# A change to a kernel

A Trainium2 kernel in raw Bass. Each change is traced through the code before it is run; then its result is given, and at the end why.

## The inputs

From the reference program:

~~~python
D_MODEL = 1024
BATCH = 1
SEQ = 256
DEPTH = 2
N_EVEN = (DEPTH + 1) // 2
N_ODD = DEPTH // 2
HEAD_DIM = 64
ATT_HEADS = 8
ATT_WIDTH = ATT_HEADS * HEAD_DIM
DILATED_BRANCHES = ((128, 1), (512, 4), (2048, 16))
ATT_QBLOCK = 64
ROPE_THETA = 10000.0
SGU_GROUPS = 8
SGU_DIM = 64
SGU_WIDTH = SGU_GROUPS * SGU_DIM
SGU_CHUNK = 128
IN_WIDTH = 3 * ATT_WIDTH + 2 * SGU_WIDTH
MIX_WIDTH = ATT_WIDTH + SGU_WIDTH
S5_GROUP = 16
S5_GROUPS = D_MODEL // S5_GROUP
S5_STATE = 64
PEER_HEADS = 8
PEER_QDIM = 256
PEER_HALF = PEER_QDIM // 2
PEER_NKEYS = 128
PEER_EXPERTS = PEER_NKEYS * PEER_NKEYS
PEER_TOPK = 16
PEER_TBLOCK = 128
RMS_EPS = 1e-6
LN_EPS = 1e-5
kernel_name = 'hybrid_dilated_sgu_s5_peer'
_drawn_inputs = setup_inputs
def setup_inputs(seed: int = 0) -> dict:
    key = jax.random.key(seed)
    ks = iter(jax.random.split(key, 32))
    def nrm(shape, scale):
        return scale * jax.random.normal(next(ks), shape, jnp.float32)
    n = jnp.arange(S5_STATE, dtype=jnp.float32)
    return {
        'x': nrm((BATCH, SEQ, D_MODEL), 1.0),
        'norm_mix_g': 1.0 + nrm((DEPTH, D_MODEL), 0.02),
        'norm_ffn_g': 1.0 + nrm((DEPTH, D_MODEL), 0.02),
        'final_norm_g': 1.0 + nrm((D_MODEL,), 0.02),
        'mix_w_in': nrm((N_EVEN, D_MODEL, IN_WIDTH), D_MODEL ** -0.5),
        'sgu_norm_g': 1.0 + nrm((N_EVEN, SGU_GROUPS, SGU_DIM), 0.02),
        'sgu_w': nrm((N_EVEN, SGU_GROUPS, SGU_CHUNK, SGU_CHUNK), SGU_CHUNK ** -0.5),
        'sgu_b': 1.0 + nrm((N_EVEN, SGU_GROUPS, SGU_CHUNK), 0.02),
        'mix_w_out': nrm((N_EVEN, MIX_WIDTH, D_MODEL), MIX_WIDTH ** -0.5),
        's5_lambda_re': -0.5 + nrm((N_ODD, S5_GROUPS, S5_STATE), 0.01),
        's5_lambda_im': math.pi * n + nrm((N_ODD, S5_GROUPS, S5_STATE), 0.01),
        's5_b_re': nrm((N_ODD, S5_GROUPS, S5_STATE, S5_GROUP), (2 * S5_GROUP) ** -0.5),
        's5_b_im': nrm((N_ODD, S5_GROUPS, S5_STATE, S5_GROUP), (2 * S5_GROUP) ** -0.5),
        's5_c_re': nrm((N_ODD, S5_GROUPS, S5_GROUP, S5_STATE), S5_STATE ** -0.5),
        's5_c_im': nrm((N_ODD, S5_GROUPS, S5_GROUP, S5_STATE), S5_STATE ** -0.5),
        's5_d': nrm((N_ODD, D_MODEL), 1.0),
        's5_log_step': jax.random.uniform(next(ks), (N_ODD, S5_GROUPS), jnp.float32,
                                          minval=math.log(1e-3), maxval=math.log(1e-1)),
        'glu_w': nrm((N_ODD, D_MODEL, D_MODEL), D_MODEL ** -0.5),
        'glu_b': nrm((N_ODD, D_MODEL), 0.01),
        'peer_wq': nrm((DEPTH, D_MODEL, PEER_HEADS * PEER_QDIM), D_MODEL ** -0.5),
        'peer_subkeys': nrm((DEPTH, 2, PEER_NKEYS, PEER_HALF), PEER_HALF ** -0.5),
        'peer_u': nrm((DEPTH, PEER_EXPERTS, D_MODEL), D_MODEL ** -0.5),
        'peer_v': nrm((DEPTH, PEER_EXPERTS, D_MODEL), PEER_HEADS ** -0.5),
    }
def setup_inputs(seed=0):
    import zlib
    import numpy as np
    out = dict(_drawn_inputs(seed))
    spreads = {}
    factors = {'final_norm_g': 27.582,
     'sgu_norm_g': 8.797,
     's5_lambda_re': 200.0,
     'glu_b': 32.29,
     'sgu_b': 2.926,
     's5_lambda_im': 31.84,
     's5_b_re': 38.728,
     's5_b_im': 38.32,
     's5_c_re': 41.056,
     's5_c_im': 39.984,
     's5_log_step': 36.016,
     'norm_ffn_g': 2.69}
    for name, (base, spread) in spreads.items():
        noise = np.random.default_rng([zlib.crc32(name.encode()), seed]).standard_normal(out[name].shape)
        drawn = base * np.exp(spread * noise) if base else spread * noise
        out[name] = __import__('jax').numpy.asarray(drawn.astype(out[name].dtype))
    for name, factor in factors.items():
        out[name] = (out[name] * factor).astype(out[name].dtype)
    return out
~~~

## The kernel

This version passes the check below. Parts that the changes do not touch are left out, as marked.

~~~python
import math
from contextlib import ExitStack
import concourse.bass as bass
from concourse import mybir
ALU = mybir.AluOpType
ACT = mybir.ActivationFunctionType
AX = mybir.AxisListType
F32 = mybir.dt.float32
U32 = mybir.dt.uint32
P = 128
SEQ = 256
D = 1024
T = SEQ // P
KC = D // P
HEADS, HD = 8, 64
AW = HEADS * HD
BANK = 512
PH, NK, TOPK = 8, 128, 16
EXPERTS = NK * NK
GROUPS = 2 * T * PH
RING = 9
AHEAD = 16
PACE = 1
DIAGS = 16
S5_TILES = 32
RMS_EPS, LN_EPS = 1e-6, 1e-5
SCALE = HD ** -0.5
LOWEST = -3.0e38
ROUND = 12582912.0
TWO_PI_HI = 6.28125
TWO_PI_LO = 2 * math.pi - 6.28125
INV_TWO_PI = 1 / (2 * math.pi)
TURN = 6.2831845
PI_BELOW = 3.1415925
NORM_T = [0, 1, 0, 1, 0, 0, 1, 1, 0, 1]
MIX_NORMS = [0, 1, 4, 6]
FFN_NORMS = [2, 3, 5, 7, 8, 9]
FFN_VEC = [0, 0, 1, 1, 2, 2]
VEC_ROW = [1, 3, 4]
WOUT_USE = [0, 5]
GLU_USE = [12, 18]
Q_USE = {(0, 0): 2, (0, 1): 3, (0, 2): 4, (0, 3): 7, (1, 3): 8, (1, 0): 9, (1, 1): 10, (1, 2): 11,
         (2, 0): 14, (2, 1): 15, (2, 2): 16, (2, 3): 17, (3, 0): 20, (3, 1): 21, (3, 2): 22, (3, 3): 23}
SHARED_USE = 8
Q_ORDER = list(Q_USE)
Q_NORM = [2, 3, 5, 7]
Z_ORDER = [(0, 0), (0, 1), (0, 2), (0, 4), (0, 3), (1, 0), (1, 1), (1, 2), (1, 4), (1, 3)]
ROUTE = (("route_keys", 0), ("route_pairs", 2), ("route_best", 4), ("route_exp", 6), ("route_index", 6),
         ("route_gate", 8))
ROUTE_AT = {1: 0, 2: 16, 3: 26, 4: 40, 5: 50, 6: 72, 7: 80, 8: 88, 9: 96, 10: 104, 11: 112, 12: 120, 13: 134, 14: 150,
            15: 166, 16: 234, 17: 242, 18: 250, 19: 260, 20: 276, 21: 292, 22: 308, 23: 324, 24: 362, 25: 370, 26: 378,
            27: 400, 28: 416, 29: 432, 30: 448, 31: 464}
ROUTE_ALL = [(name, 0) for name, _ in ROUTE]
PRELUDE = [("norm_T", 0), ("hT_copy", 0), ("norm_sq", 0), ("norm_ms", 0), ("norm_sd", 0), ("norm_r", 0),
# ... lines 55 to 65 left out
def between():
    work = {n: {} for n in range(GROUPS)}
    def at(n, slot, *stages):
        work[n + slot // TOPK].setdefault(slot % TOPK, []).extend(stages)
    def query(n, slot, phase, b):
        at(n, slot, ("q_mm", phase, b, 0, 3))
        at(n, slot + 1, ("q_mm", phase, b, 3, 6))
        at(n, slot + 2, ("q_mm", phase, b, 6, 8))
        at(n, slot + 3, ("q_in", phase, b))
        at(n, slot + 4, ("q_turn", phase, b))
        at(n, slot + 6, ("q_copy", phase, b))
        at(n, slot + 7, ("q_score", phase, b))
        at(n, slot + 9, ("q_keep", phase, b))
    def norm(n, slot, m):
        for i, name in enumerate(("norm_sq", "norm_ms", "norm_sd", "norm_h", "norm_T", "hT_copy")):
            if m < 8 or i < 4:
                at(n, slot + i, (name, m))
    def mix_norm(n, slot, m):
        for i, name in enumerate(("norm_sq", "norm_ms", "norm_sd", "norm_r", "norm_d", "norm_T", "hT_copy")):
            at(n, slot + i, (name, m))
    def product(n, slot, name, *which):
        at(n, slot, (name, *which, 0, 3))
        at(n, slot + 1, (name, *which, 3, 6))
        at(n, slot + 2, (name, *which, 6, 8))
    def attention(n, slot, a):
        for i, name in enumerate(("att_scores", "att_max", "att_exp", "att_den", "att_pT", "att_pT_copy", "att_o")):
            at(n, slot + i, (name, a))
# ... lines 93 to 111 left out
    norm(3, 8, 3)
    query(3, 14, 0, 3)
    query(4, 4, 1, 3)
    for slot, *names in ((78, "s5_dt"), (79, "s5_th"), (80, "s5_dec"), (81, "s5_n"), (82, "s5_trig"), (84, "s5_k"),
                         (86, "s5_b0"), (90, "s5_b1"), (106, "s5_bT"), (108, "s5_bT_copy")):
        at(0, slot, (names[0],))
    query(0, 76, 1, 0)
    query(0, 84, 1, 1)
    query(0, 92, 1, 2)
    for t in range(T):
        g = PH * (t + 1)
        at(g, 2, ("y_sum", 2 + 2 * t))
# ... lines 124 to 157 left out
WORK = between()
LAST = [("y_sum", 7), ("norm_sq", 9), ("norm_ms", 9), ("norm_sd", 9), ("norm_h", 9)]
C_ID, C_CNT, C_NEG, C_COS, C_SIN, C_NSIN, C_IOTA, C_TIME, C_HPI, C_ONE = 0, 128, 512, 896, 960, 1024, 1088, 1104, 1232, 1233
C_ALL = 1361
def trunk(nc, x_in, vecs, cols_in, cst_in, w_in, sgu_g, sgu_wT, sgu_bT, w_out, s5_par, s5_b, s5_c, glu_w, wq, skT, uv_tab,
          out):
    with ExitStack() as ctx:
        def sb(name, shape, dt=F32):
            return ctx.enter_context(nc.sbuf_tensor(name, shape, dt))
        def sem(name):
            return ctx.enter_context(nc.semaphore(name))
        x = sb("x", [P, T, D])
        h = sb("h", [P, T, D])
        hTs = [sb(f"hT{t}", [P, KC, P]) for t in range(T)]
# ... lines 172 to 174 left out
        cols = sb("cols", [P, 3 * KC])
# ... lines 176 to 179 left out
        sq_warm = tiny[:, 14:15]
        rings = sb("rings", [P, 8 * 2 * D])
        wst = sb("wst", [P, 2, KC, BANK])
        mem = sb("mem", [P, 9472])
        dgs = sb("dgs", [P, KC * BANK])
        scr = sb("scr", [P, 2048])
        sgw = sb("sgw", [P, D])
        ps = ctx.enter_context(nc.psum_tensor("ps", [P, 8, BANK], F32))
        def four(bank):
            return ps[:, bank, :].rearrange("p (a s) -> p a s", a=4)
        ident = cst[:, C_ID:C_ID + P]
# ... lines 191 to 204 left out
        def part(start, size, pattern="p (a s) -> p a s", **dims):
            ap = mem[:, start:start + size]
            return ap.rearrange(pattern, **dims) if dims else ap
        akT, aqT = part(0, 1024, a=4), part(1024, 1024, a=4)
        vv, zu, zg = (part(2048 + 1024 * i, 1024, a=T) for i in range(3))
        E = [part(5120 + BANK * i, BANK) for i in range(2)]
        PT = [part(6144 + BANK * i, BANK) for i in range(2)]
        sg_tmp, sg_gain = (part(7168 + BANK * i, BANK) for i in range(2))
        rot_a, rot_b = (part(8448 + BANK * i, BANK) for i in range(2))
        negmax, den, rden = (sb(n, [P, 16]) for n in ("negmax", "den", "rden"))
        mu, var, lsd, lrs = (sb(n, [P, 8]) for n in ("mu", "var", "lsd", "lrs"))
        sgb = sb("sgb", [P, 8])
        ring = [rings[:, 2 * D * i:2 * D * (i + 1)] for i in range(8)] + [dgs[:, 2 * D:4 * D]]
        qs = part(8448, BANK)
        qT = part(8960, BANK, a=4)
        S = scr[:, :].rearrange("p (g k) -> p g k", g=PH)
        diag = dgs[:, 0:DIAGS * P].rearrange("p (s t) -> p s t", s=DIAGS)
        cand = sb("cand", [P, 512])
        cand_a, cand_b = cand[:, 0:256], cand[:, 256:512]
        key_b = cand_b.rearrange("p (a k) -> p a k", a=2)
# ... lines 225 to 230 left out
        idx = [sb(f"idx{i}", [P, TOPK], U32) for i in range(AHEAD)]
# ... lines 232 to 252 left out
        ld_id, ld_win0b, ld_cst, ld_sgu, ld_sk, ld_s5, ld_c, ld_b, st_out = (
            sem(n) for n in ("ld_id", "ld_win0b", "ld_cst", "ld_sgu", "ld_sk", "ld_s5", "ld_c", "ld_b", "st_out"))
        ld_win = [sem(f"ld_win{n}") for n in range(5)]
        ld_w = [sem(f"ld_w{i}") for i in range(2)]
        ld_vec, ld_col, ld_row = sem("ld_vec"), sem("ld_col"), sem("ld_row")
        got = [sem(f"got{b}") for b in range(RING)]
        r_ok, rd_ok, sn_done, dt5_ok, dd_ok = (sem(n) for n in ("r_ok", "rd_ok", "sn_done", "dt5_ok", "dd_ok"))
        sq_done, ms_done, sd_done, h_done, nT_done, hT_act, hT_dve, x_done, w_used = (sem(n) for n in (
            "sq_done", "ms_done", "sd_done", "h_done", "nT_done", "hT_act", "hT_dve", "x_done", "w_used"))
# ... lines 262 to 266 left out
        (qs_act, qt_done, qt_dve, s_done, s_act, idx_ok, cs_ok, exp_ok, share_ok, dot_ok, v_done, diag_ok) = (
            sem(n) for n in ("qs_act", "qt_done", "qt_dve", "s_done", "s_act", "idx_ok", "cs_ok", "exp_ok",
                             "share_ok", "dot_ok", "v_done", "diag_ok"))
# ... lines 270 to 276 left out
        def att_units(a):
            return (0, [(0, 4), (1, 4)]) if a == 0 else (1, [(4 * a - 4, 2), (4 * a - 3, 2)])
        def bc(ap, dims):
            at = dims.index(None)
            for _ in range(at):
                ap = ap.unsqueeze(1)
            for _ in range(len(dims) - 1 - at):
                ap = ap.unsqueeze(len(ap.shape))
            return ap.to_broadcast([ap.shape[0]] + [ap.shape[1 + at] if d is None else d for d in dims])
        def block_of(use):
            return use - (use >= SHARED_USE)
        def score_cols(p, b):
            c = 2 * (b if p == 0 else (b + 1) % 4)
            return slice(c, c + 2)
        def z_evacs(zi, on_dve):
            return sum((n < 2) == on_dve for _, n in Z_ORDER[:zi])
        @block.sync
        def _(sp):
            def load_vec(v):
                if v:
                    sp.wait_ge(h_done, 2 * v)
                r = VEC_ROW[v]
                sp.dma_start(vec[:, :], vecs[r:r + 1, :].to_broadcast([P, D])).then_inc(ld_vec, 16)
            def load_row(t):
                sp.wait_ge(tab_ok, KC * (t + 1))
                sp.dma_start(glu_row, vecs[6:7, :]).then_inc(ld_row, 16)
            blocks = []
            for m, ns in ((w_out, (0, 1)), (wq[0], (0, 1, 2)), (w_out, (0, 1)), (wq[0], (3, 0, 1, 2)), (glu_w, (0, 1)),
                          (wq[1], (0, 1, 2, 3)), (glu_w, (0, 1)), (wq[1], (0, 1, 2, 3))):
                blocks += [(m, n) for n in ns]
            def load_w(*which):
                for w in which:
                    if w >= 2:
                        last_use = w - 2 + (w - 2 >= SHARED_USE - 1)
                        sp.wait_ge(w_used, last_use + 1)
                    m, n = blocks[w]
                    m = m.rearrange("(k p) n -> p k n", p=P)
                    sp.dma_start(wst[:, w % 2, :, :], m[:, :, n * BANK:(n + 1) * BANK]).then_inc(ld_w[w % 2], 16)
            w_v = w_in.rearrange("(k p) n -> p k n", p=P)
            def load_win(n, k0=0, k1=KC):
                sem_ = ld_win0b if k0 else ld_win[n]
                sp.dma_start(win[n][:, k0:k1, :], w_v[:, k0:k1, n * BANK:(n + 1) * BANK]).then_inc(sem_, 16)
            sp.dma_start(x[:, 0, :], x_in[0:P, :]).then_inc(ld_x[0], 16)
            sp.dma_start(ident, cst_in[:, C_ID:C_ID + P]).then_inc(ld_id, 16)
            sp.dma_start(cols[:, :], cols_in).then_inc(ld_col, 16)
            load_win(0, 0, KC // 2)
            load_win(0, KC // 2, KC)
            load_win(1)
            sp.dma_start(cst[:, P:], cst_in[:, P:]).then_inc(ld_cst, 16)
            sp.dma_start(x[:, 1, :], x_in[P:2 * P, :]).then_inc(ld_x[1], 16)
            load_win(2)
            load_win(4)
            load_win(3)
            sp.dma_start(sgw[:, :], sgu_wT).then_inc(ld_sgu, 16)
            sp.dma_start(sg_gain, sgu_g.to_broadcast([P, AW])).then_inc(ld_sgu, 16)
            sp.dma_start(sgb[:, :], sgu_bT).then_inc(ld_sgu, 16)
            sp.dma_start(s5p[:, :], s5_par).then_inc(ld_s5, 16)
            load_w(0, 1)
            load_vec(0)
            sp.dma_start(sk[:, :, :, :], skT).then_inc(ld_sk, 16)
            load_w(2, 3, 4, 5, 6)
            sp.wait_ge(sp_done, T)
            sp.dma_start(c_raw, s5_c).then_inc(ld_c, 16)
            load_w(7)
            sp.wait_ge(mix_done, T)
            sp.dma_start(b_raw, s5_b).then_inc(ld_b, 16)
            load_w(8, 9, 10)
            load_vec(1)
            load_w(11, 12)
            load_row(0)
            load_w(13, 14, 15, 16, 17, 18)
            load_row(1)
            load_w(19, 20)
            load_vec(2)
            load_w(21, 22)
            for t in range(T):
                sp.wait_ge(h_done, 5 + t)
                sp.dma_start(out[t * P:(t + 1) * P, :], h[:, t, :]).then_inc(st_out, 16)
            sp.wait_ge(st_out, 16 * T)
        @block.gpsimd
        def _(pool):
            pool.wait_ge(ld_sgu, 48)
            sg3 = sgw[:, :].rearrange("p (h i) -> p h i", h=8)
            nc.gpsimd.affine_select(out=sg3, in_=sg3, pattern=[[0, 8], [1, P]], compare_op=ALU.is_ge, fill=0.0, base=0,
                                    channel_multiplier=-1).then_inc(sgm_ok, 1)
            for g in range(GROUPS * TOPK):
                n, s = g // TOPK, g % TOPK
                if s == 0:
                    pool.wait_ge(idx_ok, n + 1)
                if g < RING and g % 2 == 0:
                    pool.wait_ge(z_done, 6 + g // 2)
                if g >= RING:
                    pool.wait_ge(v_done, g - RING + 1)
                nc.gpsimd.indirect_dma_start(
                    out=ring[g % RING], out_offset=None, in_=uv_tab,
                    in_offset=bass.IndirectOffsetOnAxis(ap=idx[n % AHEAD][:, s:s + 1], axis=0)).then_inc(got[g % RING], 16)
        @block.scalar
        def _(act):
            A = nc.scalar
            def warm():
                A.activation(sq_warm, half_pi, ACT.Sqrt)
            def norm_sq(m):
                t = NORM_T[m]
                if m < 2:
                    act.wait_ge(ld_x[t], 16)
                else:
                    act.wait_ge(x_done, 2 * (m - 1))
                A.activation(h[:, t, :], x[:, t, :], ACT.Square, accum_out=ss[:, t:t + 1]).then_inc(sq_done, 1)
            def norm_sd(m):
                t = NORM_T[m]
                act.wait_ge(ms_done, m + 1)
                A.activation(sd[:, t:t + 1], ms[:, t:t + 1], ACT.Sqrt).then_inc(sd_done, 1)
            def norm_d(m):
                act.wait_ge(r_ok, MIX_NORMS.index(m) + 1)
                if m == 6:
                    act.wait_ge(yc_done, KC)
                A.activation(one_diag[:, :], ident, ACT.Copy, scale=rstd[:, NORM_T[m]:NORM_T[m] + 1]).then_inc(rd_ok, 1)
# ... lines 394 to 404 left out
            def z_out(zi):
                t, n = Z_ORDER[zi]
                if n >= 2:
                    act.wait_ge(z_done, zi + 1)
                    dst, fn = {2: (vv, ACT.Copy), 3: (zu, ACT.Gelu_apprx_tanh), 4: (zg, ACT.Gelu_apprx_tanh)}[n]
                    act.wait_ge(r_ok, t + 1)
                    A.activation(dst[:, t, :], ps[:, 4 + zi % 2, :], fn, scale=rstd[:, t:t + 1]).then_inc(z_act, 1)
            def s5_dt():
                act.wait_ge(ld_s5, 16)
                A.activation(dt_, log_step, ACT.Exp).then_inc(dt_ok, 1)
            def s5_dec():
                act.wait_ge(th_ok, 1)
                A.activation(dec, lrdt, ACT.Exp).then_inc(dec_ok, 1)
            def qkT_copy(t):
                act.wait_ge(qkT_done, 2 * t + 1)
                A.activation(aqT[:, :, t * P:(t + 1) * P], four(2), ACT.Copy).then_inc(qT_act, 1)
# ... lines 421 to 430 left out
            def att_pT_copy(a):
                for i in range(2):
                    act.wait_ge(pT_done, 2 * a + i + 1)
                    A.activation(PT[i], ps[:, 2 + i, :], ACT.Copy).then_inc(pT_act, 1)
            def sgu_sd(t):
                act.wait_ge(lnv_done, t + 1)
                A.activation(lsd[:, :], var[:, :], ACT.Sqrt).then_inc(lsd_done, 1)
            def mixT_copy(t):
                act.wait_ge(mT_done, 2 * t + 1)
                A.activation(hTs[t][:, 0:4, :], four(0), ACT.Copy).then_inc(mT_act, 1)
            def q_in(p, b):
                k = Q_ORDER.index((p, b))
                act.wait_ge(w_used, Q_USE[p, b] + 1)
                act.wait_ge(z_dve, 3 if k == 0 else 4)
                if k > 0:
                    act.wait_ge(qt_done, k)
                A.activation(qs, ps[:, 2, :], ACT.Copy).then_inc(qs_act, 1)
            def q_keep(p, b):
                k = Q_ORDER.index((p, b))
                act.wait_ge(s_done, k + 1)
                cols = score_cols(p, b)
                if p > 0:
                    last = cols.stop if p == 1 else PH * (p - 1) + 2 * b + 2
                    act.wait_ge(idx_ok, last)
                A.activation(S[:, cols, :], ps[:, 3, :].rearrange("p (a s) -> p a s", a=2),
                             ACT.Copy).then_inc(s_act, 1)
# ... lines 457 to 467 left out
            def s5_bT_copy():
                for b in range(4):
                    act.wait_ge(bT_done, b + 1)
                    A.activation(bT[:, 4 * b:4 * b + 4, :], four(b), ACT.Copy).then_inc(bT_act, 1)
            def s5_turns(t, c):
                if c == 0 and t == 1:
                    act.wait_ge(w_used, GLU_USE[0] + 2)
                for j in range(4):
                    A.activation(turns[:, j, :], time_row, ACT.Copy, scale=thp[:, 4 * c + j:4 * c + j + 1])
                act.drain()
                A.activation(whole, turns, ACT.Copy, bias=ROUND).then_inc(whole_ok, 1)
# ... lines 479 to 489 left out
            def s5_decay(t, c):
                ci = KC * t + c
                if ci == 0:
                    act.wait_ge(cz_zero, 3)
                else:
                    act.wait_ge(sn_done, ci)
                A.activation(decay[:, :, 1:P], dec[:, 4 * c:4 * c + 4].unsqueeze(2).to_broadcast([P, 4, P - 1]),
                             ACT.Copy).then_inc(dt5_ok, 1)
# ... lines 498 to 510 left out
            def s5_gelu(t, half):
                act.wait_ge(yc_done, KC * t + 4 * (half + 1))
                A.activation(hTs[t][:, 4 * half:4 * half + 4, :], four(4 + 2 * t + half),
                             ACT.Gelu_apprx_tanh).then_inc(g_ok, 1)
            def glu_sig(t, b):
                act.wait_ge(w_used, GLU_USE[t] + b + 1)
                A.activation(gate[:, b * BANK:(b + 1) * BANK], ps[:, 2 + b, :], ACT.Tanh, scale=0.5).then_inc(sig_ok, 1)
            def gate_exp(n):
                act.wait_ge(cs_ok, n + 1)
                if n >= 2:
                    act.wait_ge(share_ok, n - 1)
                A.activation(gexp[n % 2][:, :], cs[n % 2][:, :], ACT.Exp, bias=ncs[n % 2],
                             accum_out=gsum[n % 2]).then_inc(exp_ok, 1)
            def weights(g):
# ... lines 525 to 527 left out
                if g == 0:
                    act.wait_ge(z_done, len(Z_ORDER))
                if g % TOPK == 0:
                    act.wait_ge(share_ok, n + 1)
# ... lines 532 to 534 left out
                for c in cols:
                    A.activation(wgt[i][:, c], gel[i][:, c], ACT.Copy, scale=share[n % AHEAD][:, c])
                act.drain()
                for k, c in enumerate(cols):
                    A.activation(diag[:, (g + k) % DIAGS, :], ident, ACT.Copy, scale=wgt[i][:, c]).then_inc(diag_ok, 1)
            stage = dict(warm=warm, norm_sq=norm_sq, norm_sd=norm_sd, hT_copy=hT_copy, z_out=z_out, s5_dt=s5_dt, s5_dec=s5_dec,
                         s5_bT_copy=s5_bT_copy, qkT_copy=qkT_copy, att_exp=att_exp, att_pT_copy=att_pT_copy, sgu_sd=sgu_sd, mixT_copy=mixT_copy,
# ... lines 542 to 544 left out
            def run(stages):
                for name, *args in stages:
                    if name in stage:
                        stage[name](*args)
# ... lines 549 to 556 left out
        def _(pe):
            PE = nc.tensor
            moved = {}
            def banks_2_3():
                for what in moved:
                    pe.wait_ge(*moved[what])
            def wait_hT(m):
                pe.wait_ge(hT_act, m + 1)
                pe.wait_ge(hT_dve, m + 1)
            def turn(bank, src, done):
                for a in range(4):
                    ins = PE.transpose(ps[:, bank, a * P:(a + 1) * P], src[:, a * P:(a + 1) * P], ident)
                ins.then_inc(done, 1)
            def product(bank, lhs, rhs, done, k0=0, k1=KC, halves=False):
                for k in range(k0, k1):
                    if halves and k == KC // 2:
                        pe.wait_ge(ld_win0b, 16)
                    ins = PE.matmul(ps[:, bank, :], lhs[:, k, :], rhs[:, k, :], start=(k == 0), stop=(k == KC - 1))
                if k1 == KC:
                    ins.then_inc(done, 1)
            def stream(bank, t, use, k0=0, k1=KC):
                w = block_of(use)
                if k0 == 0:
                    pe.wait_ge(ld_w[w % 2], 16 * (w // 2 + 1))
                product(bank, hTs[t], wst[:, w % 2, :, :], w_used, k0, k1)
            def norm_T(m):
                t = NORM_T[m]
                if m == 0:
                    pe.wait_ge(ld_id, 16)
                if m == 1:
                    pe.wait_ge(p_done, 2)
                if m < 2:
                    pe.wait_ge(ld_x[t], 16)
                elif m in MIX_NORMS:
                    pe.wait_ge(rd_ok, MIX_NORMS.index(m) - 1)
                else:
                    pe.wait_ge(h_done, FFN_NORMS.index(m) + 1)
                for b in range(2):
                    if m < 2:
                        turn(b, x[:, t, b * BANK:(b + 1) * BANK], nT_done)
                    elif m in MIX_NORMS:
                        for a in range(4):
                            ins = PE.matmul(ps[:, b, a * P:(a + 1) * P], x[:, t, b * BANK + a * P:b * BANK + (a + 1) * P],
                                            one_diag[:, :], start=True, stop=True)
                        ins.then_inc(nT_done, 1)
                    else:
                        turn(b, h[:, t, b * BANK:(b + 1) * BANK], nT_done)
            def z(zi, k0, k1):
                t, n = Z_ORDER[zi]
                if k0 == 0:
                    wait_hT(t)
                    pe.wait_ge(ld_win[n], 16)
                if k0 == 0 and zi >= 2:
                    on_dve = Z_ORDER[zi - 2][1] < 2
                    pe.wait_ge(z_dve if on_dve else z_act, z_evacs(zi - 1, on_dve))
                product(4 + zi % 2, hTs[t], win[n], z_done, k0, k1, halves=(n == 0))
            def qk_turn(t):
                pe.wait_ge(z_dve, 2 * (t + 1))
                if t == 1:
                    pe.wait_ge(pT_act, 2)
                    banks_2_3()
                for w in range(2):
                    turn(2 + w, qk[w], qkT_done)
                moved["q"], moved["k"] = (qT_act, t + 1), (kT_dve, t + 1)
# ... lines 621 to 632 left out
            def att_pT(a):
                banks_2_3()
                for i in range(2):
                    pe.wait_ge(p_done, 2 * a + i + 1)
                    turn(2 + i, E[i], pT_done)
                moved["pT"] = (pT_act, 2 * a + 2)
# ... lines 639 to 649 left out
            def sgu_mm(t):
                pe.wait_ge(sgm_ok, 1)
                pe.wait_ge(g_done, t + 1)
                for g in range(8):
                    cols = slice(g * 64, (g + 1) * 64)
                    ins = PE.matmul(ps[:, 7, cols], sgw[:, g * P:(g + 1) * P], zg[:, t, cols],
                                    start=True, stop=True)
                ins.then_inc(sp_done, 1)
            def mix_T(t):
                pe.wait_ge(mix_done, t + 1)
                if t == 0:
                    wait_hT(1)
                for b in range(2):
                    turn(b, h[:, t, b * BANK:(b + 1) * BANK], mT_done)
            def w_mm(t, b, k0, k1):
                if k0 == 0:
                    pe.wait_ge(mT_act, t + 1)
                    pe.wait_ge(mT_dve, t + 1)
                    banks_2_3()
                stream(2 + b, t, WOUT_USE[t] + b, k0, k1)
            def q_mm(p, b, k0, k1):
                if k0 == 0:
                    wait_hT(Q_NORM[p])
                    banks_2_3()
                stream(2, p % T, Q_USE[p, b], k0, k1)
            def q_turn(p, b):
                k = Q_ORDER.index((p, b))
                banks_2_3()
                pe.wait_ge(qs_act, k + 1)
                turn(3, qs, qt_done)
                moved["qs"] = (qs_act, k + 1)
            def q_score(p, b):
                k = Q_ORDER.index((p, b))
                pe.wait_ge(qt_dve, k + 1)
                pe.wait_ge(ld_sk, 16)
                for a in range(4):
                    ins = PE.matmul(ps[:, 3, a * P:(a + 1) * P], qT[:, a, :], sk[:, p // T, a % 2, :], start=True, stop=True)
                ins.then_inc(s_done, 1)
                moved["scores"] = (s_act, k + 1)
# ... lines 689 to 727 left out
            def gate_T(t, b):
                pe.wait_ge(g_ok, 2 * t + b + 1)
                for a in range(4):
                    ins = PE.transpose(ps[:, b, a * P:(a + 1) * P], hTs[t][:, 4 * b + a, :], ident)
                ins.then_inc(gT_done, 1)
            def glu_mm(t, b, k0, k1):
                pe.wait_ge(g_ok, 2 * t + 1 + (k1 > 4))
                use = GLU_USE[t] + b
                w = block_of(use)
                if k0 == 0:
                    pe.wait_ge(ld_w[w % 2], 16 * (w // 2 + 1))
                    pe.wait_ge(ld_row, 16 * (t + 1))
                    banks_2_3()
                    PE.matmul(ps[:, 2 + b, :], one_row, glu_row[:, b * BANK:(b + 1) * BANK], start=True, stop=False)
                for k in range(k0, k1):
                    ins = PE.matmul(ps[:, 2 + b, :], hTs[t][:, k, :], wst[:, w % 2, k, :], start=False, stop=(k == KC - 1))
                if k1 == KC:
                    ins.then_inc(w_used, 1)
            def expert(g):
                n, t = g // TOPK, g // TOPK // PH % T
                if g == 0:
                    pe.wait_ge(z_act, z_evacs(len(Z_ORDER), False))
                pe.wait_ge(diag_ok, g + 1)
                for half, b in ((0, 0), (1, 1), (0, 1), (1, 0)):
                    rows = slice(64 * half, 64 * half + 64)
                    ins = PE.matmul(ps[64 * b:64 * b + 64, 4 + 2 * t + half, :], diag[rows, g % DIAGS, rows],
                                    ring[g % RING][rows, D + b * BANK:D + (b + 1) * BANK],
                                    start=(g % (PH * TOPK) == 0), stop=(g % (PH * TOPK) == PH * TOPK - 1))
                ins.then_inc(v_done, 1)
            stage = dict(norm_T=norm_T, z=z, qk_turn=qk_turn, att_scores=att_scores, att_pT=att_pT, att_o=att_o, sgu_mm=sgu_mm,
                         mix_T=mix_T, w_mm=w_mm, q_mm=q_mm, q_turn=q_turn, q_score=q_score, s5_bT=s5_bT, s5_in=s5_in,
                         s5_out=s5_out, gate_T=gate_T, glu_mm=glu_mm)
            def run(stages):
                for name, *args in stages:
                    if name in stage:
                        stage[name](*args)
# ... lines 764 to 772 left out
        def _(dve):
            V = nc.vector
            def norm_ms(m):
                t = NORM_T[m]
                dve.wait_ge(sq_done, m + 1)
                V.tensor_scalar(ms[:, t:t + 1], ss[:, t:t + 1], 1.0 / D, RMS_EPS, ALU.mult, ALU.add).then_inc(ms_done, 1)
# ... lines 779 to 788 left out
            def norm_h(m):
                t = NORM_T[m]
                dve.wait_ge(sd_done, m + 1)
                V.reciprocal(rstd[:, t:t + 1], sd[:, t:t + 1])
                dve.drain()
                dve.wait_ge(ld_vec, 16 * (FFN_VEC[FFN_NORMS.index(m)] + 1))
                V.scalar_tensor_tensor(h[:, t, :], x[:, t, :], rstd[:, t:t + 1], vec[:, :], ALU.mult,
                                       ALU.mult).then_inc(h_done, 1)
            def hT_copy(m):
                dve.wait_ge(nT_done, 2 * m + 2)
                hT = hTs[NORM_T[m]][:, 4:8, :]
                if m in MIX_NORMS:
                    dve.wait_ge(ld_col, 16)
                    V.tensor_tensor(hT, four(1), bc(mix_gain[MIX_NORMS.index(m)][:, 4:8], [None, P]),
                                    ALU.mult).then_inc(hT_dve, 1)
                else:
                    V.tensor_copy(hT, four(1)).then_inc(hT_dve, 1)
            def residual(t, b, term):
                xs = x[:, t, b * BANK:(b + 1) * BANK]
                V.tensor_tensor(xs, xs, term, ALU.add).then_inc(x_done, 1)
# ... lines 809 to 824 left out
            def s5_th():
# ... lines 826 to 836 left out
                dve.drain()
                V.tensor_scalar(th, th, PI_BELOW, -PI_BELOW, ALU.min, ALU.max).then_inc(thr_ok, 1)
                dve.drain()
                V.tensor_scalar(thp, th, INV_TWO_PI, None, ALU.mult)
                dve.drain()
            def qkT_copy(t):
                dve.wait_ge(qkT_done, 2 * t + 2)
                V.tensor_copy(akT[:, :, t * P:(t + 1) * P], four(3)).then_inc(kT_dve, 1)
            def att_max(a):
                t, units = att_units(a)
                for i, (h0, nh) in enumerate(units):
# ... lines 848 to 852 left out
                    dve.drain()
                    V.tensor_reduce(negmax[:, cols], e3, AX.X, ALU.max, negate=True).then_inc(nm_done, 1)
            def att_den(a):
                t, units = att_units(a)
                for i, (h0, nh) in enumerate(units):
                    cols = slice(8 * t + h0, 8 * t + h0 + 2 * nh - 1, 2)
                    dve.wait_ge(ex_done, 2 * a + i + 1)
                    e3 = E[i].rearrange("p (h k) -> p h k", h=nh)
                    V.tensor_tensor(e3, e3, bc(count[t], [nh, None]), ALU.mult)
                    dve.drain()
                    V.tensor_reduce(den[:, cols], e3, AX.X, ALU.add).then_inc(p_done, 1)
            def sgu_var(t):
                dve.wait_ge(z_act, 2 + 3 * t)
                g3 = zg[:, t, :].rearrange("p (g d) -> p g d", g=8)
                s3 = sg_tmp.rearrange("p (g d) -> p g d", g=8)
                V.tensor_reduce(mu[:, :], g3, AX.X, ALU.add)
                dve.drain()
                V.scalar_tensor_tensor(g3, bc(mu[:, :], [None, 64]), -1.0 / 64, g3, ALU.mult, ALU.add)
                dve.drain()
                V.tensor_tensor(s3, g3, g3, ALU.mult)
                dve.drain()
                V.tensor_reduce(var[:, :], s3, AX.X, ALU.add)
                dve.drain()
                V.tensor_scalar(var[:, :], var[:, :], 1.0 / 64, LN_EPS, ALU.mult, ALU.add).then_inc(lnv_done, 1)
            def sgu_norm(t):
                g3 = zg[:, t, :].rearrange("p (g d) -> p g d", g=8)
                dve.wait_ge(lsd_done, t + 1)
                V.reciprocal(lrs[:, :], lsd[:, :])
                dve.drain()
                V.tensor_tensor(g3, g3, bc(lrs[:, :], [None, 64]), ALU.mult)
                dve.drain()
                dve.wait_ge(ld_sgu, 48)
                V.tensor_tensor(zg[:, t, :], zg[:, t, :], sg_gain, ALU.mult).then_inc(g_done, 1)
            def sgu_gate(t):
                dve.wait_ge(sp_done, t + 1)
                dve.wait_ge(z_act, 3 + 3 * t)
                s3 = sg_tmp.rearrange("p (g d) -> p g d", g=8)
                V.tensor_tensor(s3, ps[:, 7, :].rearrange("p (g d) -> p g d", g=8), bc(sgb[:, :], [None, 64]), ALU.add)
                dve.drain()
                V.tensor_tensor(h[:, t, AW:2 * AW], sg_tmp, zu[:, t, :], ALU.mult)
                dve.drain()
            def mix(t):
                dve.wait_ge(o_done, (1, 3)[t])
                V.reciprocal(rden[:, 8 * t:8 * t + 8], den[:, 8 * t:8 * t + 8])
                dve.drain()
                V.tensor_tensor(h[:, t, 0:AW].rearrange("p (h d) -> p h d", h=HEADS),
                                ps[:, 6, :].rearrange("p (h d) -> p h d", h=HEADS),
                                bc(rden[:, 8 * t:8 * t + 8], [None, HD]), ALU.mult).then_inc(mix_done, 1)
            def mixT_copy(t):
                dve.wait_ge(mT_done, 2 * t + 2)
                V.tensor_copy(hTs[t][:, 4:8, :], four(1)).then_inc(mT_dve, 1)
            def w_sum(t, b):
                dve.wait_ge(w_used, WOUT_USE[t] + b + 1)
                residual(t, b, ps[:, 2 + b, :])
            def q_copy(p, b):
                k = Q_ORDER.index((p, b))
                dve.wait_ge(qt_done, k + 1)
                if k > 0:
                    dve.wait_ge(s_done, k)
                V.tensor_copy(qT, four(3)).then_inc(qt_dve, 1)
# ... lines 913 to 968 left out
            def s5_b0():
                dve.wait_ge(ld_b, 16)
                s5_scaled(0)
                dve.drain()
            def s5_b1():
                s5_scaled(1).then_inc(b_ok, 1)
            def s5_frac(t, c):
                dve.wait_ge(whole_ok, KC * t + c + 1)
                V.scalar_tensor_tensor(whole, whole, ROUND, turns, ALU.subtract, ALU.subtract).then_inc(frac_ok, 1)
            def s5_tabs(ci):
                return (tab[ci % 2][:, v, :, :].unsqueeze(1).to_broadcast([P, 2, 4, P]) for v in range(2))
# ... lines 980 to 1002 left out
            def s5_add(t, c):
                V.tensor_tensor(by_cos[:, 0, :, :], by_cos[:, 0, :, :], by_sin[:, 1, :, :], ALU.add)
                V.tensor_tensor(by_cos[:, 1, :, :], by_cos[:, 1, :, :], by_sin[:, 0, :, :], ALU.subtract)
                dve.drain()
                if t == 1:
                    V.tensor_tensor(by_cos[:, :, :, 0], by_cos[:, :, :, 0], z_last[:, :, 4 * c:4 * c + 4], ALU.add)
                    dve.drain()
# ... lines 1010 to 1018 left out
            def s5_back(t, c):
                cos, sin = s5_tabs(KC * t + c)
                V.tensor_tensor(by_sin, by_cos, sin, ALU.mult).then_inc(d_ok, 1)
                dve.drain()
                V.tensor_tensor(by_cos, by_cos, cos, ALU.mult).then_inc(d_ok, 1)
            def glu_sum(t, b):
                cols_ = slice(b * BANK, (b + 1) * BANK)
                dve.wait_ge(sig_ok, 2 * t + b + 1)
                dve.wait_ge(gT_done, 2 * t + b + 1)
                V.scalar_tensor_tensor(gate[:, cols_], gate[:, cols_], 1.0, ps[:, b, :], ALU.add, ALU.mult)
                dve.drain()
                xs = x[:, t, cols_]
                V.scalar_tensor_tensor(xs, gate[:, cols_], 0.5, xs, ALU.mult, ALU.add).then_inc(x_done, 1)
# ... lines 1032 to 1080 left out
            def route_gate(n):
                i = n % 2
                dve.wait_ge(exp_ok, n + 1)
                V.reciprocal(grec[i], gsum[i])
                dve.drain()
                V.tensor_scalar(share[n % AHEAD][:, :], gexp[i][:, :], grec[i], None, ALU.mult).then_inc(share_ok, 1)
            def dot_product(g):
                n, s, t = g // TOPK, g % TOPK, g // TOPK // PH % T
                u = ring[g % RING][:, 0:D]
                dve.wait_ge(got[g % RING], 16 * (g // RING + 1))
                V.tensor_tensor_reduce(out=u, in0=u, in1=h[:, t, :], scale=1.0, scalar=0.0, op0=ALU.mult, op1=ALU.add,
                                       accum_out=dots[n % 2][:, s:s + 1]).then_inc(dot_ok, 1)
            stage = dict(norm_ms=norm_ms, norm_h=norm_h, hT_copy=hT_copy, z_out=z_out, s5_th=s5_th, qkT_copy=qkT_copy,
# ... lines 1094 to 1099 left out
            def run(stages):
                for name, *args in stages:
                    if stage.get(name):
                        stage[name](*args)
# ... lines 1104 to 1135 left out
def kernel(x, norm_mix_g, norm_ffn_g, final_norm_g, mix_w_in, sgu_norm_g, sgu_w, sgu_b, mix_w_out, s5_lambda_re,
# ... lines 1137 to 1142 left out
    def states(v):
        v = a(v)
        v = v.reshape((32, 2, 64) + v.shape[2:])
        return v.transpose((1, 2, 0) + tuple(range(3, v.ndim))).reshape((P, 32) + v.shape[3:])
# ... lines 1147 to 1168 left out
    for name, v in data.items():
        v = np.ascontiguousarray(v)
        arrays[f"in_{name}_dram"] = v
        args.append(nc.dram_tensor(f"in_{name}_dram", v.shape, mybir.dt.from_np(v.dtype), kind="ExternalInput").ap())
    args.append(nc.dram_tensor("out_0_dram", (SEQ, D), F32, kind="ExternalOutput").ap())
# ... lines 1174 to 1177 left out
~~~

## The check

Each version is built for the chip and then run in the instruction-level simulator with its race detector on. The run must end, and the outputs must be finite and agree with the reference within bounds. A version can fail by a data race, a semaphore race, a deadlock, NaN or inf, wrong values, a read of memory that it has not written, or a refusal by the build. The simulator fills memory that was never written with NaN and refuses most reads of bytes that still belong to an earlier tile.

## Change 1, to the kernel above

~~~diff
--- before.py
+++ after.py
@@ -18,10 +18,11 @@
 PH, NK, TOPK = 8, 128, 16
 EXPERTS = NK * NK
 GROUPS = 2 * T * PH
-RING = 9
-AHEAD = 16
+SHORT, RING = 8, 10
+SHORT_ROWS = 80
+AHEAD = 8
 PACE = 1
-DIAGS = 16
+DIAGS = 7
 S5_TILES = 32
 RMS_EPS, LN_EPS = 1e-6, 1e-5
 SCALE = HD ** -0.5
@@ -39,15 +40,16 @@
 VEC_ROW = [1, 3, 4]
 WOUT_USE = [0, 5]
 GLU_USE = [12, 18]
-Q_USE = {(0, 0): 2, (0, 1): 3, (0, 2): 4, (0, 3): 7, (1, 3): 8, (1, 0): 9, (1, 1): 10, (1, 2): 11,
+Q_USE = {(0, 0): 2, (0, 1): 3, (0, 2): 4, (0, 3): 7, (1, 3): 8, (1, 2): 9, (1, 0): 10, (1, 1): 11,
          (2, 0): 14, (2, 1): 15, (2, 2): 16, (2, 3): 17, (3, 0): 20, (3, 1): 21, (3, 2): 22, (3, 3): 23}
-SHARED_USE = 8
+BLOCK_OF = [0, 1, 2, 3, 4, 0, 1, 5, 5, 4, 6, 7] + list(range(8, 20))
+BUFFER = [0, 1, 2, 2, 2, 0, 1, 0] + [1, 0] * 6
 Q_ORDER = list(Q_USE)
 Q_NORM = [2, 3, 5, 7]
-Z_ORDER = [(0, 0), (0, 1), (0, 2), (0, 4), (0, 3), (1, 0), (1, 1), (1, 2), (1, 4), (1, 3)]
+Z_ORDER = [(0, 0), (0, 1), (0, 2), (0, 4), (0, 3), (1, 3), (1, 0), (1, 1), (1, 2), (1, 4)]
 ROUTE = (("route_keys", 0), ("route_pairs", 2), ("route_best", 4), ("route_exp", 6), ("route_index", 6),
          ("route_gate", 8))
-ROUTE_AT = {1: 0, 2: 16, 3: 26, 4: 40, 5: 50, 6: 72, 7: 80, 8: 88, 9: 96, 10: 104, 11: 112, 12: 120, 13: 134, 14: 150,
+ROUTE_AT = {1: 0, 2: 16, 3: 26, 4: 40, 5: 50, 6: 76, 7: 84, 8: 94, 9: 102, 10: 110, 11: 118, 12: 126, 13: 134, 14: 150,
             15: 166, 16: 234, 17: 242, 18: 250, 19: 260, 20: 276, 21: 292, 22: 308, 23: 324, 24: 362, 25: 370, 26: 378,
             27: 400, 28: 416, 29: 432, 30: 448, 31: 464}
 ROUTE_ALL = [(name, 0) for name, _ in ROUTE]
@@ -112,12 +114,12 @@
     norm(3, 8, 3)
     query(3, 14, 0, 3)
     query(4, 4, 1, 3)
+    query(4, 10, 1, 2)
     for slot, *names in ((78, "s5_dt"), (79, "s5_th"), (80, "s5_dec"), (81, "s5_n"), (82, "s5_trig"), (84, "s5_k"),
                          (86, "s5_b0"), (90, "s5_b1"), (106, "s5_bT"), (108, "s5_bT_copy")):
         at(0, slot, (names[0],))
-    query(0, 76, 1, 0)
-    query(0, 84, 1, 1)
-    query(0, 92, 1, 2)
+    query(5, 1, 1, 0)
+    query(5, 9, 1, 1)
     for t in range(T):
         g = PH * (t + 1)
         at(g, 2, ("y_sum", 2 + 2 * t))
@@ -180,6 +182,7 @@
         sq_warm = tiny[:, 14:15]
         rings = sb("rings", [P, 8 * 2 * D])
         wst = sb("wst", [P, 2, KC, BANK])
+        dia = sb("dia", [P, DIAGS * P])
         mem = sb("mem", [P, 9472])
         dgs = sb("dgs", [P, KC * BANK])
         scr = sb("scr", [P, 2048])
@@ -214,11 +217,12 @@
         negmax, den, rden = (sb(n, [P, 16]) for n in ("negmax", "den", "rden"))
         mu, var, lsd, lrs = (sb(n, [P, 8]) for n in ("mu", "var", "lsd", "lrs"))
         sgb = sb("sgb", [P, 8])
-        ring = [rings[:, 2 * D * i:2 * D * (i + 1)] for i in range(8)] + [dgs[:, 2 * D:4 * D]]
+        ring = [w[:, 2 * D * i:2 * D * (i + 1)] for w, rows in ((rings, SHORT), (dgs, RING - SHORT)) for i in range(rows)]
+        weights_in = [wst[:, 0, :, :], wst[:, 1, :, :], dgs[:, :].rearrange("p (k n) -> p k n", k=KC)]
         qs = part(8448, BANK)
         qT = part(8960, BANK, a=4)
         S = scr[:, :].rearrange("p (g k) -> p g k", g=PH)
-        diag = dgs[:, 0:DIAGS * P].rearrange("p (s t) -> p s t", s=DIAGS)
+        diag = dia[:, :].rearrange("p (s t) -> p s t", s=DIAGS)
         cand = sb("cand", [P, 512])
         cand_a, cand_b = cand[:, 0:256], cand[:, 256:512]
         key_b = cand_b.rearrange("p (a k) -> p a k", a=2)
@@ -253,7 +257,7 @@
         ld_id, ld_win0b, ld_cst, ld_sgu, ld_sk, ld_s5, ld_c, ld_b, st_out = (
             sem(n) for n in ("ld_id", "ld_win0b", "ld_cst", "ld_sgu", "ld_sk", "ld_s5", "ld_c", "ld_b", "st_out"))
         ld_win = [sem(f"ld_win{n}") for n in range(5)]
-        ld_w = [sem(f"ld_w{i}") for i in range(2)]
+        ld_w = [sem(f"ld_w{i}") for i in range(3)]
         ld_vec, ld_col, ld_row = sem("ld_vec"), sem("ld_col"), sem("ld_row")
         got = [sem(f"got{b}") for b in range(RING)]
         r_ok, rd_ok, sn_done, dt5_ok, dd_ok = (sem(n) for n in ("r_ok", "rd_ok", "sn_done", "dt5_ok", "dd_ok"))
@@ -283,10 +287,20 @@
             for _ in range(len(dims) - 1 - at):
                 ap = ap.unsqueeze(len(ap.shape))
             return ap.to_broadcast([ap.shape[0]] + [ap.shape[1 + at] if d is None else d for d in dims])
+        def ring_at(g):
+            return g % SHORT if g < SHORT_ROWS else (g - SHORT_ROWS) % RING
+        def ring_turn(g):
+            b = ring_at(g)
+            return sum(ring_at(r) == b for r in range(g + 1))
+        def row_ahead(g):
+            earlier = [r for r in range(g) if ring_at(r) == ring_at(g)]
+            return earlier[-1] if earlier else -1
+        def nth_in(w):
+            return sum(BUFFER[i] == BUFFER[w] for i in range(w + 1))
         def block_of(use):
-            return use - (use >= SHARED_USE)
+            return BLOCK_OF[use]
         def score_cols(p, b):
-            c = 2 * (b if p == 0 else (b + 1) % 4)
+            c = 2 * ((2, 3, 1, 0)[b] if p == 1 else b)
             return slice(c, c + 2)
         def z_evacs(zi, on_dve):
             return sum((n < 2) == on_dve for _, n in Z_ORDER[:zi])
@@ -301,17 +315,20 @@
                 sp.wait_ge(tab_ok, KC * (t + 1))
                 sp.dma_start(glu_row, vecs[6:7, :]).then_inc(ld_row, 16)
             blocks = []
-            for m, ns in ((w_out, (0, 1)), (wq[0], (0, 1, 2)), (w_out, (0, 1)), (wq[0], (3, 0, 1, 2)), (glu_w, (0, 1)),
-                          (wq[1], (0, 1, 2, 3)), (glu_w, (0, 1)), (wq[1], (0, 1, 2, 3))):
+            for m, ns in ((w_out, (0, 1)), (wq[0], (0, 1, 2, 3, 0, 1)), (glu_w, (0, 1)), (wq[1], (0, 1, 2, 3)),
+                          (glu_w, (0, 1)), (wq[1], (0, 1, 2, 3))):
                 blocks += [(m, n) for n in ns]
             def load_w(*which):
                 for w in which:
-                    if w >= 2:
-                        last_use = w - 2 + (w - 2 >= SHARED_USE - 1)
+                    earlier = [v for v in range(w) if BUFFER[v] == BUFFER[w]]
+                    if earlier:
+                        last_use = max(u for u in range(len(BLOCK_OF)) if BLOCK_OF[u] == earlier[-1])
                         sp.wait_ge(w_used, last_use + 1)
+                    elif BUFFER[w] == 2:
+                        sp.wait_ge(z_done, Z_ORDER.index((1, 3)) + 1)
                     m, n = blocks[w]
                     m = m.rearrange("(k p) n -> p k n", p=P)
-                    sp.dma_start(wst[:, w % 2, :, :], m[:, :, n * BANK:(n + 1) * BANK]).then_inc(ld_w[w % 2], 16)
+                    sp.dma_start(weights_in[BUFFER[w]], m[:, :, n * BANK:(n + 1) * BANK]).then_inc(ld_w[BUFFER[w]], 16)
             w_v = w_in.rearrange("(k p) n -> p k n", p=P)
             def load_win(n, k0=0, k1=KC):
                 sem_ = ld_win0b if k0 else ld_win[n]
@@ -334,21 +351,21 @@
             load_w(0, 1)
             load_vec(0)
             sp.dma_start(sk[:, :, :, :], skT).then_inc(ld_sk, 16)
-            load_w(2, 3, 4, 5, 6)
+            load_w(2, 3, 4, 5)
             sp.wait_ge(sp_done, T)
             sp.dma_start(c_raw, s5_c).then_inc(ld_c, 16)
-            load_w(7)
+            load_w(6)
             sp.wait_ge(mix_done, T)
             sp.dma_start(b_raw, s5_b).then_inc(ld_b, 16)
-            load_w(8, 9, 10)
+            load_w(7)
             load_vec(1)
-            load_w(11, 12)
+            load_w(8, 9)
             load_row(0)
-            load_w(13, 14, 15, 16, 17, 18)
+            load_w(10, 11, 12, 13, 14, 15)
             load_row(1)
-            load_w(19, 20)
+            load_w(16, 17)
             load_vec(2)
-            load_w(21, 22)
+            load_w(18, 19)
             for t in range(T):
                 sp.wait_ge(h_done, 5 + t)
                 sp.dma_start(out[t * P:(t + 1) * P, :], h[:, t, :]).then_inc(st_out, 16)
@@ -363,13 +380,15 @@
                 n, s = g // TOPK, g % TOPK
                 if s == 0:
                     pool.wait_ge(idx_ok, n + 1)
-                if g < RING and g % 2 == 0:
-                    pool.wait_ge(z_done, 6 + g // 2)
-                if g >= RING:
-                    pool.wait_ge(v_done, g - RING + 1)
+                if g < SHORT and g % 2 == 0:
+                    pool.wait_ge(z_done, 7 + g // 2)
+                if row_ahead(g) >= 0:
+                    pool.wait_ge(v_done, row_ahead(g) + 1)
+                elif ring_at(g) == SHORT:
+                    pool.wait_ge(w_used, Q_USE[1, 2] + 1)
                 nc.gpsimd.indirect_dma_start(
-                    out=ring[g % RING], out_offset=None, in_=uv_tab,
-                    in_offset=bass.IndirectOffsetOnAxis(ap=idx[n % AHEAD][:, s:s + 1], axis=0)).then_inc(got[g % RING], 16)
+                    out=ring[ring_at(g)], out_offset=None, in_=uv_tab,
+                    in_offset=bass.IndirectOffsetOnAxis(ap=idx[n % AHEAD][:, s:s + 1], axis=0)).then_inc(got[ring_at(g)], 16)
         @block.scalar
         def _(act):
             A = nc.scalar
@@ -441,7 +460,7 @@
             def q_in(p, b):
                 k = Q_ORDER.index((p, b))
                 act.wait_ge(w_used, Q_USE[p, b] + 1)
-                act.wait_ge(z_dve, 3 if k == 0 else 4)
+                act.wait_ge(z_dve, 2 if k == 0 else 4)
                 if k > 0:
                     act.wait_ge(qt_done, k)
                 A.activation(qs, ps[:, 2, :], ACT.Copy).then_inc(qs_act, 1)
@@ -450,7 +469,7 @@
                 act.wait_ge(s_done, k + 1)
                 cols = score_cols(p, b)
                 if p > 0:
-                    last = cols.stop if p == 1 else PH * (p - 1) + 2 * b + 2
+                    last = {1: cols.stop, 2: 2 * PH, 3: 2 * PH + cols.stop}[p]
                     act.wait_ge(idx_ok, last)
                 A.activation(S[:, cols, :], ps[:, 3, :].rearrange("p (a s) -> p a s", a=2),
                              ACT.Copy).then_inc(s_act, 1)
@@ -535,6 +554,8 @@
                 for c in cols:
                     A.activation(wgt[i][:, c], gel[i][:, c], ACT.Copy, scale=share[n % AHEAD][:, c])
                 act.drain()
+                if g >= DIAGS:
+                    act.wait_ge(v_done, g - DIAGS + 1)
                 for k, c in enumerate(cols):
                     A.activation(diag[:, (g + k) % DIAGS, :], ident, ACT.Copy, scale=wgt[i][:, c]).then_inc(diag_ok, 1)
             stage = dict(warm=warm, norm_sq=norm_sq, norm_sd=norm_sd, hT_copy=hT_copy, z_out=z_out, s5_dt=s5_dt, s5_dec=s5_dec,
@@ -577,8 +598,8 @@
             def stream(bank, t, use, k0=0, k1=KC):
                 w = block_of(use)
                 if k0 == 0:
-                    pe.wait_ge(ld_w[w % 2], 16 * (w // 2 + 1))
-                product(bank, hTs[t], wst[:, w % 2, :, :], w_used, k0, k1)
+                    pe.wait_ge(ld_w[BUFFER[w]], 16 * nth_in(w))
+                product(bank, hTs[t], weights_in[BUFFER[w]], w_used, k0, k1)
             def norm_T(m):
                 t = NORM_T[m]
                 if m == 0:
@@ -735,12 +756,12 @@
                 use = GLU_USE[t] + b
                 w = block_of(use)
                 if k0 == 0:
-                    pe.wait_ge(ld_w[w % 2], 16 * (w // 2 + 1))
+                    pe.wait_ge(ld_w[BUFFER[w]], 16 * nth_in(w))
                     pe.wait_ge(ld_row, 16 * (t + 1))
                     banks_2_3()
                     PE.matmul(ps[:, 2 + b, :], one_row, glu_row[:, b * BANK:(b + 1) * BANK], start=True, stop=False)
                 for k in range(k0, k1):
-                    ins = PE.matmul(ps[:, 2 + b, :], hTs[t][:, k, :], wst[:, w % 2, k, :], start=False, stop=(k == KC - 1))
+                    ins = PE.matmul(ps[:, 2 + b, :], hTs[t][:, k, :], weights_in[BUFFER[w]][:, k, :], start=False, stop=(k == KC - 1))
                 if k1 == KC:
                     ins.then_inc(w_used, 1)
             def expert(g):
@@ -751,7 +772,7 @@
                 for half, b in ((0, 0), (1, 1), (0, 1), (1, 0)):
                     rows = slice(64 * half, 64 * half + 64)
                     ins = PE.matmul(ps[64 * b:64 * b + 64, 4 + 2 * t + half, :], diag[rows, g % DIAGS, rows],
-                                    ring[g % RING][rows, D + b * BANK:D + (b + 1) * BANK],
+                                    ring[ring_at(g)][rows, D + b * BANK:D + (b + 1) * BANK],
                                     start=(g % (PH * TOPK) == 0), stop=(g % (PH * TOPK) == PH * TOPK - 1))
                 ins.then_inc(v_done, 1)
             stage = dict(norm_T=norm_T, z=z, qk_turn=qk_turn, att_scores=att_scores, att_pT=att_pT, att_o=att_o, sgu_mm=sgu_mm,
@@ -862,7 +883,7 @@
                     dve.drain()
                     V.tensor_reduce(den[:, cols], e3, AX.X, ALU.add).then_inc(p_done, 1)
             def sgu_var(t):
-                dve.wait_ge(z_act, 2 + 3 * t)
+                dve.wait_ge(z_act, (2, 6)[t])
                 g3 = zg[:, t, :].rearrange("p (g d) -> p g d", g=8)
                 s3 = sg_tmp.rearrange("p (g d) -> p g d", g=8)
                 V.tensor_reduce(mu[:, :], g3, AX.X, ALU.add)
@@ -1086,8 +1107,8 @@
                 V.tensor_scalar(share[n % AHEAD][:, :], gexp[i][:, :], grec[i], None, ALU.mult).then_inc(share_ok, 1)
             def dot_product(g):
                 n, s, t = g // TOPK, g % TOPK, g // TOPK // PH % T
-                u = ring[g % RING][:, 0:D]
-                dve.wait_ge(got[g % RING], 16 * (g // RING + 1))
+                u = ring[ring_at(g)][:, 0:D]
+                dve.wait_ge(got[ring_at(g)], 16 * ring_turn(g))
                 V.tensor_tensor_reduce(out=u, in0=u, in1=h[:, t, :], scale=1.0, scalar=0.0, op0=ALU.mult, op1=ALU.add,
                                        accum_out=dots[n % 2][:, s:s + 1]).then_inc(dot_ok, 1)
             stage = dict(norm_ms=norm_ms, norm_h=norm_h, hT_copy=hT_copy, z_out=z_out, s5_th=s5_th, qkT_copy=qkT_copy,
~~~

### Trace

1. Hunks in order:
   - Constants: ring becomes 8 rows, then 10 from row 80; `AHEAD` 8; `DIAGS` 7.
   - `Q_USE`, `BLOCK_OF`, `BUFFER`: order of layer-0 queries, use-to-block and block-to-buffer maps.
   - `Z_ORDER`: (1,3) moves to index 5. `ROUTE_AT`: groups 6 to 12 move.
   - `between`: queries at slots 74, 81, 89.
   - `dia`: new SBUF tensor for diag. `ring`, `weights_in`: dgs becomes two ring rows and weight buffer 2.
   - `ld_w[2]`, helpers, `score_cols`, SP loads, pool waits.
   - ACT: `q_in` z_dve 2, `q_keep` waits, `weights` waits v_done. PE: `stream`, `glu_mm`, `expert`. DVE: `sgu_var`, `dot_product`.

2. Do the maps match? Blocks: 0,1 = w_out n 0,1; 2 to 7 = wq[0] n 0,1,2,3,0,1; 8,9 glu; 10 to 13 wq[1]; 14,15 glu; 16 to 19 wq[1]. Uses 2,3,4 take blocks 2,3,4 (n 0,1,2). Uses 5,6 take 0,1 again. Uses 7 and 8, (0,3) and (1,3), take 5 (n 3). Use 9, (1,2), takes 4 (n 2). Uses 10,11 take 6,7 (n 0,1). Uses 12 to 23 take 8 to 19. `BLOCK_OF` has 24 entries and `BUFFER` 20. All agree.

3. Is a buffer reloaded under a reader? Block 3 waits w_used 3, block 4 waits 4, block 5 waits 6 (block 0's last use is 5), block 6 waits 7, block 7 waits 9, block 8 waits 11, block 9 waits 12, and block 19 (after 17) waits 22. Each is the previous block's last use plus one. Reader thresholds are `16 * nth_in(w)`: use 4 needs ld_w[2] 48, use 5 needs ld_w[0] 16, use 7 needs 32, use 9 needs 48 again. No second load on one of these semaphores is outstanding with an earlier one, because the earlier block has been used. This meets the Trainium skill's DMA page, which warns against two DMAs in flight sharing one semaphore.

4. Who owned dgs earlier? The old waits `6 + g // 2` pair ring rows with (1,0), (1,1), (1,2), (1,4), and row 8 in dgs with (1,3), so the first content of dgs is win 3. Block 2 now waits `z_done` 6, and index 5 is (1,3): the last reader has finished. Rows 0,2,4,6 wait 7,8,9,10, which are (1,0), (1,1), (1,2), (1,4). Correct.

5. Does weight buffer 2 overlap ring rows 8, 9? Row 88 has `ring_at` 8 and no earlier row, so pool waits w_used 10, which is use 9 complete, the last use of block 4. Row 89 has no wait of its own, but pool is a single program and passed row 88's wait. Diag is no longer in dgs. Closed.

6. Ring counts. Row 7: slot 7, turn 1. Row 8: slot 0, waits v_done 1, turn 2. Row 79: slot 7. Row 80: slot 0, row ahead 72, v_done 73, turn 11, threshold 176. Row 90: slot 0, row ahead 80. Row 511: 431 % 10 = 1, row ahead 501. DVE, pool and PE all use `ring_at`. Closed.

7. Diag slots: is slot (g+k)%7 overwritten early? `act.wait_ge(v_done, g - DIAGS + 1)` covers k = 0: weights(7) waits expert 0. For k = 1 it would be one short. How `cols` is built is left out; `PACE = 1` suggests one column, and no printed line shows more. No fault can be rested on this. Every element expert reads is written by ACT under the same g % 7.

8. `AHEAD` 8: is idx or share overwritten early? Group 8 routes at 94 against group 0's rows to 15; group 15 at 166 against group 7's to 127; group 16 at 234 against 143; group 31 at 464 against 383. DVE has by then waited `got` for the old group's rows, so their gathers have finished reading idx. Those later gathers also waited v_done, hence the old group's weights. The margin is dozens of rows. Closed.

9. Scores. Phase 1 order b = 3,2,0,1 gives columns 0-2, 2-4, 4-6, 6-8. Keeps fall at slots 77, 83, 90, 98. They need idx_ok 2, 4, 6, 8; group 7 is indexed at 84 + 6 = 90. Routes 8, 10, 12, 14 start at 94, 110, 126, 150, after their keeps. Phase 2 waits 16: group 15 is indexed at 172, and group 16 routes at 234; the phase-2 query's slot is left out. Phase 3's 16 + cols.stop equals the old number.

10. Can the denser queries lock up? At slot 81 PE runs q_score(1,2), then q_mm(1,0), whose `banks_2_3` waits s_act 6 from ACT's q_keep at slot 83. That is two slots ahead; the old spacing already reached one ahead. If ACT runs weights per slot, row 82's explicit wait is v_done 76, expert 75. PE at slot 81 has passed that unless experts lag more than about five rows. Loop code is left out; no printed cycle. Slot 89 waits for 90, as before. Bank 2 is protected by qs_act, bank 3 by s_act, qT by s_done.

11. Z consumers. z_act now counts (0,2), (0,4), (0,3), (1,3), (1,2), (1,4). zg of t = 1 is number 6, matching `(2, 6)[t]`; zu needs 3 and 6, and sgu_gate has those. z8 waits z6's evacuation and z9 waits z7's, so expert 0's full z_act count still implies banks 4 and 5 are empty. DVE evacuations are now indexes 0,1,6,7, so before index 6 only z_dve 2 is reachable, fitting `q_in`'s 2 (qs shares rot_a). The prelude order and att_o's wait are left out.

12. Could SP stall? Order: block 5 needs w_used 6, then sp_done, c_raw, block 6 at 7, mix_done, b_raw, block 7 at 9. Uses 5 and 6 need mix_T(1), whose gating needs sp_done 2 without c_raw. b_raw arrives after use 6; s5_b0 is at 86 and use 7 is at 62, after it. Block 2's wait needs z index 5 before the first query on PE; old z_dve 3 also demanded index 5 before q_in.

13. Space: dia adds 3584 bytes; idx gives back 512, and share, if sized by `AHEAD`, another 512. The total cannot be formed. Operands stay SBUF fp32.

14. No fault is shown. The riskiest new access is the gather into dgs at rows 88 and 89, closed by `pool.wait_ge(w_used, Q_USE[1, 2] + 1)`. Remaining doubt is a cycle through the unseen loops and prelude. The forecast is a pass.

Verdict before the run: it passes the check (chance of passing: 72 in 100).

### Result

The version passed the check. It also gave the right result on a Trainium2 chip.

## Why change 1 passed

A near version deadlocked:

~~~text
DeadlockException: Deadlock detected!
simulate(): machine quiescent with 7 timeline(s) still parked — deadlock:
  Core 0: PE waits for SP, SP waits for PE.
  Core 0: PE is stuck at I-8516 (EventSemaphore, just before kernel.py:762): ld_row (Sem121) is 0 and must be >= 16. SP I-96 (DMACopy, kernel.py:316) would add 16, but comes 1 instruction after I-94, where SP is stuck; 1 more instruction would add to it.
  Core 0: SP is stuck at I-94 (DMACopy, kernel.py:331): w_used (Sem145) is 12 and must be >= 13. PE I-8533 (Matmult, kernel.py:764) would add 1, but comes 15 instructions after I-8516, where PE is stuck; 11 more instructions would add to it.
[cut]
~~~

From that version to this one:

~~~diff
--- before.py
+++ after.py
@@ -358,13 +358,13 @@
             sp.wait_ge(mix_done, T)
             sp.dma_start(b_raw, s5_b).then_inc(ld_b, 16)
-            load_w(7, 8)
+            load_w(7)
             load_vec(1)
-            load_w(9, 10)
+            load_w(8, 9)
             load_row(0)
-            load_w(11, 12, 13, 14, 15, 16)
+            load_w(10, 11, 12, 13, 14, 15)
             load_row(1)
-            load_w(17, 18)
+            load_w(16, 17)
             load_vec(2)
-            load_w(19)
+            load_w(18, 19)
             for t in range(T):
                 sp.wait_ge(h_done, 5 + t)
~~~

The easiest place to break was the sync engine's own order. Its waits run in sequence, so every `load_w` ahead of `load_row` must be releasable without that row. The code and the message together decide this.

Use 12 is `glu_mm(0, 0)`, with `GLU_USE = [12, 18]`. It executes `pe.wait_ge(ld_row, 16 * (t + 1))` before its matmuls. In this version `load_w(8, 9)` precedes `load_row(0)`. Block 8 follows block 6 in buffer 1 (use 10, `w_used` 11), and block 9 follows block 7 in buffer 0 (use 11, `w_used` 12). Neither needs use 12.

The near version had `load_w(9, 10)` there. Block 10 follows block 8 in buffer 1, whose use is 12, so it waits for `w_used` 13. The message shows that: SP I-94 sees 12 and needs 13, PE I-8516 sees `ld_row` 0 and needs 16, and SP I-96, which would add 16, comes after I-94.

The second row repeats the pattern. Blocks up to 15 need at most `w_used` 18, ahead of use 18. The near version's block 16 before `load_row(1)` would need 19, use 18 itself, which waits for `ld_row` 32 (not run; the first cycle stopped it).

The trace in hindsight. The forecast was right, but the real risk was only half closed. Step 3 found "block 8 waits 11, block 9 waits 12", the numbers that make the order safe. Step 12 asked "Could SP stall?" yet ended its walk of the loads at block 7 and never set `load_row` against `glu_mm`.

Step 11 is false in "zu needs 3 and 6": with (1,3) now the fourth ACT evacuation, zu needs 3 and 4; `sgu_gate` waits for 6, which covers it.

Steps 7, 10 and 11 left doubts on unseen lines (`weights`, the run loops, the prelude), and step 10's five-row lag was an estimate. The result settles that no such cycle or race appeared in this run; the chip result was also right.

To carry over. When weight blocks are renumbered or rebuffered, work out which use each `load_w` ahead of `load_row` waits for, and check that neither this use nor any use ahead of it waits for that row.
